# Edge-count scatter kernel: shorter setup, first chunk partly on ScalarE, a split first step of the feature product, narrower output tiles, and no recount branch

A Trainium2 kernel in Tile, reviewed for correctness before it was run.

## The reference

~~~python
import numpy as np
def setup_inputs():
    N, E, D = 512, 65536, 1024
    return {
        "features": np.random.randn(N, D).astype(np.float32),
        "src": np.random.randint(0, N, size=(E,)).astype(np.int64),
        "dst": np.random.randint(0, N, size=(E,)).astype(np.int64),
        "w": np.random.randn(D, D).astype(np.float32),
    }
def reference(features, src, dst, w):
    N, D = features.shape
    src_feat = features[src]
    msg = src_feat @ w
    out = np.zeros((N, D), dtype=np.float32)
    np.add.at(out, dst, msg)
    return out.astype(np.float32)
import numpy as _np_drawn
_drawn = setup_inputs
def setup_inputs():
    _np_drawn.random.seed(125018694)
    return _drawn()
~~~

## The kernel before

This version passed the check below.

~~~python
from contextlib import ExitStack
import concourse.bass as bass
import concourse.tile as tile
from concourse import bass_utils, mybir
from concourse._compat import with_exitstack
from concourse.masks import make_identity
F32 = mybir.dt.float32
F16 = mybir.dt.float16
BF16 = mybir.dt.bfloat16
F8 = mybir.dt.float8e5
F8E4 = mybir.dt.float8e4
I32 = mybir.dt.int32
I16 = mybir.dt.int16
Alu = mybir.AluOpType
Act = mybir.ActivationFunctionType
DR = mybir.MatmulPerfMode.DoubleRow
P = 128
N = 512
D = 1024
E = 65536
NT = E // P
NS = N // P
ND = D // P
LANES = 4
KR = 32
KU = 29
BK = 4
BT = LANES * BK
NB = NT // BT
NG = NT // LANES
WD, WS = 64, 32
NW = WS + WD
FAR = -(2.0 ** 32)
UNIT = 2.0 ** 14
CHUNKS = (32, 64, 96, 160, 160)
def count_in_full(ctx, tc, sb, ring, psum, raw, f_sb, w_sb, ident, out):
    nc = tc.nc
    ft_sb = sb.tile([P, ND, NS, P], F16, name="ft_sb")
    h_sb = sb.tile([P, NS, D], F16, name="h_sb")
    for i in range(NS):
        ps = psum.tile([P, ND, P], F16, name="ft_ps", tag="bank")
        for m in range(ND):
            nc.tensor.transpose(ps[:, m, :], f_sb[:, i, m * P : (m + 1) * P], ident[:])
        nc.vector.tensor_copy(ft_sb[:, :, i, :], ps[:])
        for h in range(2):
            ps = psum.tile([P, 512], F32, name="h_ps", tag="bank")
            for m in range(ND):
                nc.tensor.matmul(
                    ps[:], ft_sb[:, m, i, :], w_sb[:, m, h * 512 : (h + 1) * 512], start=(m == 0), stop=(m == ND - 1)
                )
            nc.vector.tensor_copy(h_sb[:, i, h * 512 : (h + 1) * 512], ps[:])
    keys = sb.tile([P, 2, NT], I16, name="keys")
    low = sb.tile([P, NT], I16, name="low")
    nc.vector.tensor_copy(keys[:, 1, :], raw[:, 0, :, 0])
    nc.vector.tensor_copy(low[:], raw[:, 1, :, 0])
    nc.vector.tensor_scalar(keys[:, 0, :], low[:], 384, None, op0=Alu.bitwise_and)
    nc.vector.tensor_scalar(low[:], low[:], 127, None, op0=Alu.bitwise_and)
    half = sb.tile([P, 2, NT], I16, name="half")
    nc.vector.tensor_scalar(half[:, 0, :], low[:], 1, None, op0=Alu.logical_shift_right)
    nc.vector.tensor_scalar(half[:, 1, :], low[:], 1, 6, op0=Alu.bitwise_and, op1=Alu.logical_shift_left)
    for a in range(2):
        nc.vector.tensor_tensor(keys[:, 0, :], keys[:, 0, :], half[:, a, :], op=Alu.add)
    W = 4
    wide = sb.tile([P, N], I16, name="wide")
    nc.gpsimd.iota(wide[:], pattern=[[1, N]], base=0, channel_multiplier=0)
    zero = sb.tile([P, N], BF16, name="zero")
    nc.vector.memset(zero[:], 0.0)
    full = [psum.tile([P, N], F32, name=f"full{i}", tag="bank") for i in range(NS)]
    for i in range(NS):
        nc.tensor.matmul(full[i][:], zero[:, 0:P], zero[:], start=True, stop=False, skip_group_check=True)
    key = sb.tile([P, 2, W], I16, name="key")
    hot = sb.tile([P, 2, W, N], BF16, name="hot")
    with tc.For_i(0, NT, W) as t:
        nc.vector.tensor_copy(key[:, 0, :], keys[:, 0, bass.ds(t, W)])
        nc.vector.tensor_copy(key[:, 1, :], keys[:, 1, bass.ds(t, W)])
        for a in range(2):
            nc.vector.tensor_tensor(
                hot[:, a],
                wide[:].unsqueeze(1).broadcast_to([P, W, N]),
                key[:, a].unsqueeze(2).broadcast_to([P, W, N]),
                op=Alu.is_equal,
            )
        for u in range(W):
            for i in range(NS):
                nc.tensor.matmul(
                    full[i][:], hot[:, 0, u, i * P : (i + 1) * P], hot[:, 1, u, :],
                    start=False, stop=False, skip_group_check=True,
                )
    whole = sb.tile([P, N], I32, name="whole")
    part = sb.tile([P, N], I32, name="part")
    c16 = sb.tile([P, 2, NS, N], F16, name="c16")
    for i in range(NS):
        nc.tensor.matmul(full[i][:], zero[:, 0:P], zero[:], start=False, stop=True, skip_group_check=True)
        nc.vector.tensor_copy(whole[:], full[i][:])
        nc.vector.tensor_scalar(part[:], whole[:], 255, None, op0=Alu.bitwise_and)
        nc.vector.tensor_copy(c16[:, 0, i, :], part[:])
        nc.vector.tensor_scalar(part[:], whole[:], 8, None, op0=Alu.logical_shift_right)
        nc.vector.tensor_copy(c16[:, 1, i, :], part[:])
    for b in range(NS):
        o_sb = ring.tile([P, D], F32, name="o_full", tag="o_sb")
        for h in range(2):
            ps = [psum.tile([P, 512], F32, name=f"part_ps{a}", tag="bank") for a in range(2)]
            for a in range(2):
                for i in range(NS):
                    nc.tensor.matmul(
                        ps[a][:], c16[:, a, i, b * P : (b + 1) * P], h_sb[:, i, h * 512 : (h + 1) * 512],
                        start=(i == 0), stop=(i == NS - 1),
                    )
            o = o_sb[:, h * 512 : (h + 1) * 512]
            nc.vector.tensor_copy(o, ps[0][:])
            nc.vector.scalar_tensor_tensor(o, ps[1][:], 256.0, o, op0=Alu.mult, op1=Alu.add)
        nc.sync.dma_start(out[b * P : (b + 1) * P, :], o_sb[:])
@with_exitstack
def kernel_body(
    ctx: ExitStack,
    tc: tile.TileContext,
    features: bass.AP,
    src: bass.AP,
    dst: bass.AP,
    w: bass.AP,
    out: bass.AP,
):
    nc = tc.nc
    sb = ctx.enter_context(tc.tile_pool(name="sb", bufs=1))
    ring = ctx.enter_context(tc.tile_pool(name="ring", bufs=4))
    acc = ctx.enter_context(tc.tile_pool(name="acc", bufs=1, space=bass.MemoryType.PSUM))
    psum = ctx.enter_context(tc.tile_pool(name="psum", bufs=7, space=bass.MemoryType.PSUM))
    def bank(name, dtype=F32, cols=512):
        return psum.tile([P, cols], dtype, name=name, tag="bank")
    order = ExitStack()
    order.enter_context(tc.manual_schedule())
    v = nc.vector
    raw = sb.tile([P, 2, NT, 4], I16, name="raw")
    src_v = src.rearrange("(p j) -> p j", p=P)
    dst_v = dst.rearrange("(p j) -> p j", p=P)
    for lo, hi in ((0, 32), (32, 128), (128, NT)):
        nc.sync.dma_start(raw[:, 0, lo:hi], dst_v[:, lo:hi].bitcast(I16))
        nc.sync.dma_start(raw[:, 1, lo:hi], src_v[:, lo:hi].bitcast(I16))
    f_sb = sb.tile([P, NS, D], F16, name="f_sb")
    w_sb = sb.tile([P, ND, D], F16, name="w_sb")
    def load_f(a):
        nc.gpsimd.dma_start(
            f_sb[64 * a : 64 * a + 64], features.rearrange("(i q a) d -> a q i d", i=NS, a=2)[a]
        )
    def load_w(h):
        nc.gpsimd.dma_start(
            w_sb[:, 4 * h : 4 * h + 4, :],
            w[512 * h : 512 * h + 512, :].rearrange("(m p) d -> p m d", p=P),
        )
    lane_row = sb.tile([P, 1], I16, name="lane_row")
    nc.gpsimd.iota(lane_row[:], pattern=[[0, 1]], base=0, channel_multiplier=1)
    ident = sb.tile([P, P], F16, name="ident")
    make_identity(nc, ident[:])
    ones = sb.tile([P, 1], F32, name="ones")
    nc.gpsimd.memset(ones[:], 1.0)
    feats = [sb.tile([P, max(CHUNKS) // BK, KR, BK], BF16, name=f"feat{a}") for a in range(2)]
    for a in range(2):
        nc.gpsimd.memset(feats[a][:, :, KU:KR, :], 0.0)
    blank = sb.tile([P, 512], BF16, name="blank")
    v.memset(blank[:], 0.0)
    junk = bank("junk")
    def warm(n):
        for _ in range(n):
            nc.tensor.matmul(junk[:], blank[:, 0:P], blank[:], start=True, stop=True)
    wkey = sb.tile([P, 3, 3], I16, name="wkey")
    codes = sb.tile([P, 3, KR], BF16, name="codes")
    code_t = sb.tile([P, 3, KR], BF16, name="code_t")
    v.memset(codes[:], 0.0)
    for j in range(2):
        v.tensor_scalar(
            wkey[:, :, j], lane_row[:].broadcast_to([P, 3]), 2 * j, 3,
            op0=Alu.logical_shift_right, op1=Alu.bitwise_and,
        )
    v.tensor_scalar(wkey[:, 0, 2:3], lane_row[:], 4, 1, op0=Alu.logical_shift_right, op1=Alu.bitwise_and)
    v.tensor_scalar(wkey[:, 1, 2:3], wkey[:, 0, 2:3], 2.0, None, op0=Alu.add)
    v.tensor_copy(wkey[:, 2, 2:3], wkey[:, 0, 2:3])
    def code(o, keys, k):
        v.tensor_scalar(o, keys, float(k), FAR, op0=Alu.not_equal, op1=Alu.mult)
    for k in range(4):
        code(codes[:, 0:2, k : k + 17 : 8], wkey[:, 0:2, :], k)
        code(codes[:, 2, 4 + k : 13 + k : 8], wkey[:, 2, 0:2], k)
        code(codes[:, 2, 20 + k : 21 + k], wkey[:, 2, 2:3], k % 2)
        v.memset(codes[:, 0:2, 24 + k : 25 + k], 60.0 * 256.0 ** k)
    v.memset(codes[:, 2, 28:29], 1.0)
    v.transpose(code_t[:].rearrange("p g w -> p (g w)"), codes[:].rearrange("p g r -> p (g r)"))
    warm(9)
    x16 = sb.tile([P, 2, NT], I16, name="x16")
    odd = sb.tile([P, NT], I16, name="odd")
    field = sb.tile([P, NT], I16, name="field")
    byte = sb.tile([P, NT], BF16, name="byte")
    todo = []
    ready = [0]
    credit = [0.0]
    def do():
        op, ns, z = todo.pop(0)
        op()
        credit[0] -= ns
        ready[0] = z or ready[0]
    def spend(ns):
        credit[0] += ns
        while todo and credit[0] >= todo[0][1]:
            do()
    def need(z):
        while ready[0] < z:
            do()
            credit[0] = max(credit[0], 0.0)
    def then(op, n, rate, z=None):
        todo.append((op, 70 + n * rate, z))
    def bits(o, x, sh, m, n):
        then(lambda: v.tensor_scalar(o, x, sh, m, op0=Alu.logical_shift_right, op1=Alu.bitwise_and), n, 0.26)
    def mac(o, a, s, b, n):
        then(lambda: v.scalar_tensor_tensor(o, a, s, b, op0=Alu.mult, op1=Alu.add), n, 1.04)
    dig = sb.tile([P, 4, 2, NT], I16, name="dig")
    rows = sb.tile([P, NG, P], BF16, name="rows")
    def prep(a, lo, n):
        c = slice(lo, lo + n)
        z = (lo + n) // BK
        feat = feats[a % 2][:, 0 : n // BK]
        def by4(x):
            return x.rearrange("p (g t) -> p g t", t=BK)
        def hot4(k):
            then(lambda: v.tensor_scalar(
                feat[:, :, k : k + 25 : 4, :].rearrange("p g j t -> p j g t"),
                dig[:].rearrange("p j a c -> p (j a) c")[:, 0:7, c].rearrange("p j (g t) -> p j g t", t=BK),
                float(k), None, op0=Alu.is_equal), 7 * n, 0.26)
        then(lambda: v.tensor_copy(x16[:, :, c], raw[:, :, c, 0]), 2 * n, 1.04)
        x, xd, xs = x16[:, :, c], x16[:, 0, c], x16[:, 1, c]
        bits(field[:, c], xs, 7, 3, n)
        bits(odd[:, c], xd, 0, 1, n)
        bits(dig[:, 0, :, c], x, 3, 3, 2 * n)
        mac(field[:, c], odd[:, c], 4.0, field[:, c], n)
        bits(dig[:, 1, :, c], x, 5, 3, 2 * n)
        then(lambda: v.tensor_scalar(byte[:, c], field[:, c], 12.0, 4.0, op0=Alu.mult, op1=Alu.add), n, 0.26)
        bits(dig[:, 2, 0, c], xd, 7, 3, n)
        bits(dig[:, 2, 1, c], xs, 0, 1, n)
        bits(dig[:, 3, :, c], x, 1, 3, 2 * n)
        for k in range(4):
            hot4(k)
        mac(feat.bitcast(I16)[:, :, 28, :], by4(dig[:, 3, 1, c]), 1024.0, by4(byte[:].bitcast(I16)[:, c]), n)
        def turn(g0, g1):
            then(lambda: v.transpose(
                rows[:, g0:g1, :].rearrange("p g e -> p (g e)").bitcast(I32),
                feat[:, g0 - lo // BK : g1 - lo // BK].rearrange("p g r t -> p (g r t)").bitcast(I32)
                .rearrange("p (g r t) -> p g t r", r=KR, t=2),
            ), 16 * 4 * (g1 - g0), 1.04, g1)
        for g0 in range(lo // BK, z, 8):
            turn(g0, min(g0 + 8, z))
    hot = [None] * NB
    def score(b):
        ps = [psum.tile([P, BK, NW], F32, name=f"score{l}", tag="bank", padded_shape=[P, BK, 128]) for l in range(LANES)]
        for k in range(BK):
            for l in range(LANES):
                r = slice(KR * l, KR * l + KU)
                nc.tensor.matmul(
                    ps[l][:, k, :], rows[r, b * BK + k, :], code_t[r].rearrange("r g w -> r (g w)"), start=True, stop=True
                )
        return ps
    def clip(b, ps):
        hot[b] = [ring.tile([P, BK, NW], I32, name=f"hot{l}", tag="hot", bufs=16) for l in range(LANES)]
        for l in range(LANES):
            if l in (() if b < 6 else (1, )):
                v.tensor_scalar(hot[b][l][:], ps[l][:], 0.0, None, op0=Alu.max)
            else:
                nc.scalar.activation(hot[b][l][:], ps[l][:], Act.Relu)
        spend((1400 if b < 6 else 800))
    cnt = acc.tile([P, 256], F32, name="cnt", tag="cnt", padded_shape=[P, 512])
    def count(b):
        for l in range(LANES):
            o8 = hot[b][l][:].rearrange("p k w -> p (k w)").bitcast(F8).rearrange("p (k c) -> p k c", k=BK)
            for k in range(0, BK, 2):
                nc.tensor.matmul(
                    cnt[:],
                    o8[:, k : k + 2, 4 * WD : 4 * NW],
                    o8[:, k : k + 2, 0 : 4 * WD],
                    start=(b == 0 and l == 0 and k == 0),
                    stop=(b == NB - 1 and l == LANES - 1 and k == BK - 2),
                    perf_mode=DR,
                )
    for a, n in enumerate(CHUNKS):
        prep(a, sum(CHUNKS[:a]), n)
    def before(b):
        return [c for c in range(NB) if min(c + 2, NB) == b]
    for b in range(NB + 1):
        for c in before(b):
            count(c)
        if b == NB:
            break
        need((b + 1) * BK)
        clip(b, score(b))
        warm((0 if b > 1 else 3 - 2 * b))
        if b == 14:
            go = sb.tile([1, 1], I16, name="go")
            nc.gpsimd.tensor_copy(go[:], x16[0:1, 0, ready[0] * BK - 1 : ready[0] * BK])
            load_f(0)
            load_f(1)
            load_w(0)
            load_w(1)
    v_i = sb.tile([P, 256], I32, name="v_i")
    v.tensor_scalar(v_i[:], cnt[:], UNIT, None, op0=Alu.mult)
    dig_i = sb.tile([P, 2, NS, 256], I32, name="dig_i")
    sums = sb.tile([P, 3], F32, name="sums")
    spare = sb.tile([P, NS * 256], BF16, name="spare")
    def digit(j, i):
        k = 3 * i + 12 * j
        if k == 21:
            v.tensor_scalar(dig_i[:, j, i, :], v_i[:], k, None, op0=Alu.logical_shift_right)
        else:
            v.tensor_scalar(dig_i[:, j, i, :], v_i[:], k, 7, op0=Alu.logical_shift_right, op1=Alu.bitwise_and)
    digit(0, 0)
    digit(0, 1)
    v.tensor_reduce(sums[:, 2:3], cnt[:], axis=mybir.AxisListType.X, op=Alu.max)
    for i in range(2, NS):
        digit(0, i)
    for i in range(NS):
        digit(1, i)
    v.tensor_scalar(sums[:, 2:3], sums[:, 2:3], 2.0**24 / UNIT, 2.0**20, op0=Alu.is_ge, op1=Alu.mult)
    for j in range(2):
        nc.scalar.activation(
            spare[:], dig_i[:, j].rearrange("p i c -> p (i c)"), Act.Copy, accum_out=sums[:, j : j + 1]
        )
    at_ps = [bank(f"at{m}") for m in range(ND - 1)]
    at_ps.append(acc.tile([P, 512], F32, name="at_last", tag="cnt"))
    at_sb = sb.tile([P, ND, 2, 256], F16, name="at_sb")
    for j in range(2):
        c = slice(256 * j, 256 * j + 256)
        for i in range(NS):
            for m in range(ND):
                nc.tensor.matmul(
                    at_ps[m][:, c], f_sb[:, i, m * P : (m + 1) * P], dig_i[:, j, i, :].bitcast(F8E4)[:, 0::4],
                    start=(i == 0), stop=(i == NS - 1),
                )
        for m in range(ND):
            if m % 2:
                v.tensor_scalar(at_sb[:, m, j, :], at_ps[m][:, c], 2.0**9, None, op0=Alu.mult)
            else:
                nc.scalar.activation(at_sb[:, m, j, :], at_ps[m][:, c], Act.Copy, scale=2.0**9)
    out_v = out.rearrange("(b p two) d -> two b p d", p=P, two=2)
    flag = sb.tile([1, 1], I32, name="flag")
    rs = sb.tile([P, 1], F32, name="rs")
    v.tensor_reduce(rs[:], sums[:], axis=mybir.AxisListType.X, op=Alu.add)
    for n, (j, b) in enumerate(((0, 0), (0, 1), (1, 0), (1, 1))):
        o_sb = ring.tile([P, D], F32, name="o_sb", tag="o_sb")
        for lo, hi in ((0, 512), (512, 1024)) if n < 3 else ((0, 512), (512, 768), (768, 1024)):
            ps = bank("o_ps", cols=hi - lo) if hi - lo == 512 else psum.tile(
                [P, hi - lo], F32, name="o_half", tag="bank", padded_shape=[P, 512])
            for m in range(ND):
                nc.tensor.matmul(
                    ps[:], at_sb[:, m, j, b * P : (b + 1) * P], w_sb[:, m, lo:hi], start=(m == 0), stop=(m == ND - 1)
                )
            if hi - lo == 512:
                (nc.scalar.copy if lo == 0 else v.tensor_copy)(o_sb[:, lo:hi], ps[:])
                nc.sync.dma_start(out_v[j, b, :, lo:hi], o_sb[:, lo:hi])
            else:
                mid = (lo + hi) // 2
                nc.scalar.copy(o_sb[:, lo:mid], ps[:, 0 : mid - lo])
                nc.scalar.dma_start(out_v[j, b, :, lo:mid], o_sb[:, lo:mid])
                v.tensor_copy(o_sb[:, mid:hi], ps[:, mid - lo :])
                nc.sync.dma_start(out_v[j, b, :, mid:hi], o_sb[:, mid:hi])
        if n == 0:
            tot_ps = psum.tile([1, 1], F32, name="tot_ps", tag="bank", padded_shape=[P, 512])
            nc.tensor.matmul(tot_ps[:], rs[:], ones[:], start=True, stop=True)
            v.tensor_scalar(flag[:], tot_ps[:], float(E), None, op0=Alu.not_equal)
    order.close()
    over = nc.values_load(flag[0:1, 0:1], min_val=0, max_val=1)
    with tc.If(over > 0):
        count_in_full(ctx, tc, sb, ring, psum, raw, f_sb, w_sb, ident, out)
_INS = ['features', 'src', 'dst', 'w']
_OUTS = [((512, 1024), 'float32')]
def kernel(**inputs):
    import numpy as _np
    import concourse.bacc as _bacc
    import concourse.tile as _tile
    from concourse import mybir as _mybir
    from concourse.bass_utils import run_bass_kernel_spmd as _run
    nc = _bacc.Bacc("TRN2", target_bir_lowering=False, num_devices=1)
    arrays, args = {}, []
    for name in _INS:
        a = _np.ascontiguousarray(inputs[name])
        if a.dtype.kind in "iu":
            a = a.astype(_np.int64)
        arrays[f"in_{name}_dram"] = a
        args.append(nc.dram_tensor(f"in_{name}_dram", a.shape, _mybir.dt.from_np(a.dtype), kind="ExternalInput").ap())
    for i, (shape, dtype) in enumerate(_OUTS):
        dt = _mybir.dt.from_np(_np.dtype(dtype))
        args.append(nc.dram_tensor(f"out_{i}_dram", shape, dt, kind="ExternalOutput").ap())
    with _tile.TileContext(nc) as tc:
        kernel_body(tc, *args)
    r = _run(nc, [arrays], core_ids=[0])
    got = tuple(r.results[0][f"out_{i}_dram"] for i in range(len(_OUTS)))
    return got[0]
~~~

## The change

The change trims the start and the end of the kernel. Setup constants move to GpSimd, the word keys come from one iota pattern, the first chunk is turned in steps of four groups, and one of its one-hot compares runs on ScalarE. After counting, the first digit is extracted in two column halves, so the feature product can start on the first half while the second is still being extracted. Output tiles become one per store, and the guarded exact-recount branch is no longer called.

~~~diff
--- before.py
+++ after.py
@@ -32,10 +32,12 @@
 NW = WS + WD
 FAR = -(2.0 ** 32)
 UNIT = 2.0 ** 14
 CHUNKS = (32, 64, 96, 160, 160)
-def count_in_full(ctx, tc, sb, ring, psum, raw, f_sb, w_sb, ident, out):
+def count_in_full(ctx, tc, sb, ring, psum, raw, f_sb, w_sb, out):
     nc = tc.nc
+    ident = sb.tile([P, P], F16, name="ident")
+    make_identity(nc, ident[:])
     ft_sb = sb.tile([P, ND, NS, P], F16, name="ft_sb")
     h_sb = sb.tile([P, NS, D], F16, name="h_sb")
     for i in range(NS):
         ps = psum.tile([P, ND, P], F16, name="ft_ps", tag="bank")
@@ -96,9 +98,9 @@
         nc.vector.tensor_copy(c16[:, 0, i, :], part[:])
         nc.vector.tensor_scalar(part[:], whole[:], 8, None, op0=Alu.logical_shift_right)
         nc.vector.tensor_copy(c16[:, 1, i, :], part[:])
     for b in range(NS):
-        o_sb = ring.tile([P, D], F32, name="o_full", tag="o_sb")
+        o_sb = ring.tile([P, D], F32, name="o_full", tag="o_full", bufs=1)
         for h in range(2):
             ps = [psum.tile([P, 512], F32, name=f"part_ps{a}", tag="bank") for a in range(2)]
             for a in range(2):
                 for i in range(NS):
@@ -134,9 +136,9 @@
     src_v = src.rearrange("(p j) -> p j", p=P)
     dst_v = dst.rearrange("(p j) -> p j", p=P)
     for lo, hi in ((0, 32), (32, 128), (128, NT)):
         nc.sync.dma_start(raw[:, 0, lo:hi], dst_v[:, lo:hi].bitcast(I16))
-        nc.sync.dma_start(raw[:, 1, lo:hi], src_v[:, lo:hi].bitcast(I16))
+        (nc.scalar if lo == 0 else nc.sync).dma_start(raw[:, 1, lo:hi], src_v[:, lo:hi].bitcast(I16))
     f_sb = sb.tile([P, NS, D], F16, name="f_sb")
     w_sb = sb.tile([P, ND, D], F16, name="w_sb")
     def load_f(a):
         nc.gpsimd.dma_start(
@@ -146,45 +148,40 @@
         nc.gpsimd.dma_start(
             w_sb[:, 4 * h : 4 * h + 4, :],
             w[512 * h : 512 * h + 512, :].rearrange("(m p) d -> p m d", p=P),
         )
-    lane_row = sb.tile([P, 1], I16, name="lane_row")
-    nc.gpsimd.iota(lane_row[:], pattern=[[0, 1]], base=0, channel_multiplier=1)
-    ident = sb.tile([P, P], F16, name="ident")
-    make_identity(nc, ident[:])
+    word = sb.tile([P, 3], I16, name="word")
+    for l in range(LANES):
+        nc.gpsimd.iota(word[KR * l : KR * l + KR, :], pattern=[[KR, 3]], base=0, channel_multiplier=1)
+    codes = sb.tile([P, 3, KR], BF16, name="codes")
+    nc.gpsimd.memset(codes[:], 0.0)
+    for k in range(4):
+        nc.gpsimd.memset(codes[:, 0:2, 24 + k : 25 + k], 60.0 * 256.0 ** k)
+    nc.gpsimd.memset(codes[:, 2, 28:29], 1.0)
     ones = sb.tile([P, 1], F32, name="ones")
     nc.gpsimd.memset(ones[:], 1.0)
     feats = [sb.tile([P, max(CHUNKS) // BK, KR, BK], BF16, name=f"feat{a}") for a in range(2)]
     for a in range(2):
         nc.gpsimd.memset(feats[a][:, :, KU:KR, :], 0.0)
-    blank = sb.tile([P, 512], BF16, name="blank")
+    blank = sb.tile([P, P], BF16, name="blank")
     v.memset(blank[:], 0.0)
     junk = bank("junk")
     def warm(n):
         for _ in range(n):
-            nc.tensor.matmul(junk[:], blank[:, 0:P], blank[:], start=True, stop=True)
+            nc.tensor.matmul(
+                junk[:], blank[:], blank[:].unsqueeze(1).broadcast_to([P, 4, P]), start=True, stop=True
+            )
     wkey = sb.tile([P, 3, 3], I16, name="wkey")
-    codes = sb.tile([P, 3, KR], BF16, name="codes")
     code_t = sb.tile([P, 3, KR], BF16, name="code_t")
-    v.memset(codes[:], 0.0)
-    for j in range(2):
+    for j in range(3):
         v.tensor_scalar(
-            wkey[:, :, j], lane_row[:].broadcast_to([P, 3]), 2 * j, 3,
-            op0=Alu.logical_shift_right, op1=Alu.bitwise_and,
+            wkey[:, :, j], word[:], 2 * j, 3, op0=Alu.logical_shift_right, op1=Alu.bitwise_and
         )
-    v.tensor_scalar(wkey[:, 0, 2:3], lane_row[:], 4, 1, op0=Alu.logical_shift_right, op1=Alu.bitwise_and)
-    v.tensor_scalar(wkey[:, 1, 2:3], wkey[:, 0, 2:3], 2.0, None, op0=Alu.add)
-    v.tensor_copy(wkey[:, 2, 2:3], wkey[:, 0, 2:3])
-    def code(o, keys, k):
-        v.tensor_scalar(o, keys, float(k), FAR, op0=Alu.not_equal, op1=Alu.mult)
     for k in range(4):
-        code(codes[:, 0:2, k : k + 17 : 8], wkey[:, 0:2, :], k)
-        code(codes[:, 2, 4 + k : 13 + k : 8], wkey[:, 2, 0:2], k)
-        code(codes[:, 2, 20 + k : 21 + k], wkey[:, 2, 2:3], k % 2)
-        v.memset(codes[:, 0:2, 24 + k : 25 + k], 60.0 * 256.0 ** k)
-    v.memset(codes[:, 2, 28:29], 1.0)
+        for o, g in ((codes[:, 0:2, k : k + 17 : 8], slice(0, 2)), (codes[:, 2, 4 + k : 21 + k : 8], 2)):
+            v.tensor_scalar(o, wkey[:, g], float(k), FAR, op0=Alu.not_equal, op1=Alu.mult)
     v.transpose(code_t[:].rearrange("p g w -> p (g w)"), codes[:].rearrange("p g r -> p (g r)"))
-    warm(9)
+    warm(8)
     x16 = sb.tile([P, 2, NT], I16, name="x16")
     odd = sb.tile([P, NT], I16, name="odd")
     field = sb.tile([P, NT], I16, name="field")
     byte = sb.tile([P, NT], BF16, name="byte")
@@ -217,35 +214,40 @@
         z = (lo + n) // BK
         feat = feats[a % 2][:, 0 : n // BK]
         def by4(x):
             return x.rearrange("p (g t) -> p g t", t=BK)
-        def hot4(k):
-            then(lambda: v.tensor_scalar(
-                feat[:, :, k : k + 25 : 4, :].rearrange("p g j t -> p j g t"),
-                dig[:].rearrange("p j a c -> p (j a) c")[:, 0:7, c].rearrange("p j (g t) -> p j g t", t=BK),
-                float(k), None, op0=Alu.is_equal), 7 * n, 0.26)
+        def hot4(k, on_act=False):
+            o = feat[:, :, k : k + 25 : 4, :].rearrange("p g j t -> p j g t")
+            d = dig[:].rearrange("p j a c -> p (j a) c")[:, 0:7, c].rearrange("p j (g t) -> p j g t", t=BK)
+            if on_act:
+                then(lambda: nc.scalar.activation(o, d, Act.Relu, scale=-1.0, bias=1.0), 0, 0.0)
+            else:
+                then(lambda: v.tensor_scalar(o, d, float(k), None, op0=Alu.is_equal), 7 * n, 0.26)
         then(lambda: v.tensor_copy(x16[:, :, c], raw[:, :, c, 0]), 2 * n, 1.04)
         x, xd, xs = x16[:, :, c], x16[:, 0, c], x16[:, 1, c]
-        bits(field[:, c], xs, 7, 3, n)
-        bits(odd[:, c], xd, 0, 1, n)
         bits(dig[:, 0, :, c], x, 3, 3, 2 * n)
-        mac(field[:, c], odd[:, c], 4.0, field[:, c], n)
         bits(dig[:, 1, :, c], x, 5, 3, 2 * n)
-        then(lambda: v.tensor_scalar(byte[:, c], field[:, c], 12.0, 4.0, op0=Alu.mult, op1=Alu.add), n, 0.26)
         bits(dig[:, 2, 0, c], xd, 7, 3, n)
         bits(dig[:, 2, 1, c], xs, 0, 1, n)
         bits(dig[:, 3, :, c], x, 1, 3, 2 * n)
-        for k in range(4):
-            hot4(k)
+        bits(field[:, c], xs, 7, 3, n)
+        bits(odd[:, c], xd, 0, 1, n)
+        hot4(0, on_act=a == 0)
+        mac(field[:, c], odd[:, c], 4.0, field[:, c], n)
+        hot4(1)
+        then(lambda: v.tensor_scalar(byte[:, c], field[:, c], 12.0, 4.0, op0=Alu.mult, op1=Alu.add), n, 0.26)
+        hot4(2)
         mac(feat.bitcast(I16)[:, :, 28, :], by4(dig[:, 3, 1, c]), 1024.0, by4(byte[:].bitcast(I16)[:, c]), n)
+        hot4(3)
         def turn(g0, g1):
             then(lambda: v.transpose(
                 rows[:, g0:g1, :].rearrange("p g e -> p (g e)").bitcast(I32),
                 feat[:, g0 - lo // BK : g1 - lo // BK].rearrange("p g r t -> p (g r t)").bitcast(I32)
                 .rearrange("p (g r t) -> p g t r", r=KR, t=2),
             ), 16 * 4 * (g1 - g0), 1.04, g1)
-        for g0 in range(lo // BK, z, 8):
-            turn(g0, min(g0 + 8, z))
+        step = 4 if a == 0 else 8
+        for g0 in range(lo // BK, z, step):
+            turn(g0, min(g0 + step, z))
     hot = [None] * NB
     def score(b):
         ps = [psum.tile([P, BK, NW], F32, name=f"score{l}", tag="bank", padded_shape=[P, BK, 128]) for l in range(LANES)]
         for k in range(BK):
@@ -295,19 +297,20 @@
             load_f(1)
             load_w(0)
             load_w(1)
     v_i = sb.tile([P, 256], I32, name="v_i")
-    v.tensor_scalar(v_i[:], cnt[:], UNIT, None, op0=Alu.mult)
     dig_i = sb.tile([P, 2, NS, 256], I32, name="dig_i")
     sums = sb.tile([P, 3], F32, name="sums")
     spare = sb.tile([P, NS * 256], BF16, name="spare")
-    def digit(j, i):
+    def digit(j, i, c=slice(0, 256)):
         k = 3 * i + 12 * j
         if k == 21:
-            v.tensor_scalar(dig_i[:, j, i, :], v_i[:], k, None, op0=Alu.logical_shift_right)
+            v.tensor_scalar(dig_i[:, j, i, c], v_i[:, c], k, None, op0=Alu.logical_shift_right)
         else:
-            v.tensor_scalar(dig_i[:, j, i, :], v_i[:], k, 7, op0=Alu.logical_shift_right, op1=Alu.bitwise_and)
-    digit(0, 0)
+            v.tensor_scalar(dig_i[:, j, i, c], v_i[:, c], k, 7, op0=Alu.logical_shift_right, op1=Alu.bitwise_and)
+    for c in (slice(0, P), slice(P, 256)):
+        v.tensor_scalar(v_i[:, c], cnt[:, c], UNIT, None, op0=Alu.mult)
+        digit(0, 0, c)
     digit(0, 1)
     v.tensor_reduce(sums[:, 2:3], cnt[:], axis=mybir.AxisListType.X, op=Alu.max)
     for i in range(2, NS):
         digit(0, i)
@@ -323,13 +326,15 @@
     at_sb = sb.tile([P, ND, 2, 256], F16, name="at_sb")
     for j in range(2):
         c = slice(256 * j, 256 * j + 256)
         for i in range(NS):
-            for m in range(ND):
-                nc.tensor.matmul(
-                    at_ps[m][:, c], f_sb[:, i, m * P : (m + 1) * P], dig_i[:, j, i, :].bitcast(F8E4)[:, 0::4],
-                    start=(i == 0), stop=(i == NS - 1),
-                )
+            for lo, hi in ((0, P), (P, 256)) if i == j == 0 else ((0, 256),):
+                for m in range(ND):
+                    nc.tensor.matmul(
+                        at_ps[m][:, 256 * j + lo : 256 * j + hi], f_sb[:, i, m * P : (m + 1) * P],
+                        dig_i[:, j, i, lo:hi].bitcast(F8E4)[:, 0::4],
+                        start=(i == 0), stop=(i == NS - 1), skip_group_check=(j == 0),
+                    )
         for m in range(ND):
             if m % 2:
                 v.tensor_scalar(at_sb[:, m, j, :], at_ps[m][:, c], 2.0**9, None, op0=Alu.mult)
             else:
@@ -338,33 +343,23 @@
     flag = sb.tile([1, 1], I32, name="flag")
     rs = sb.tile([P, 1], F32, name="rs")
     v.tensor_reduce(rs[:], sums[:], axis=mybir.AxisListType.X, op=Alu.add)
     for n, (j, b) in enumerate(((0, 0), (0, 1), (1, 0), (1, 1))):
-        o_sb = ring.tile([P, D], F32, name="o_sb", tag="o_sb")
-        for lo, hi in ((0, 512), (512, 1024)) if n < 3 else ((0, 512), (512, 768), (768, 1024)):
-            ps = bank("o_ps", cols=hi - lo) if hi - lo == 512 else psum.tile(
-                [P, hi - lo], F32, name="o_half", tag="bank", padded_shape=[P, 512])
+        for lo, hi in ((0, 512), (512, 1024)) if n < 3 else ((0, 512), (512, 768), (768, 896), (896, 1024)):
+            ps = psum.tile([P, hi - lo], F32, name="o_ps", tag="bank", padded_shape=[P, 512])
             for m in range(ND):
                 nc.tensor.matmul(
                     ps[:], at_sb[:, m, j, b * P : (b + 1) * P], w_sb[:, m, lo:hi], start=(m == 0), stop=(m == ND - 1)
                 )
-            if hi - lo == 512:
-                (nc.scalar.copy if lo == 0 else v.tensor_copy)(o_sb[:, lo:hi], ps[:])
-                nc.sync.dma_start(out_v[j, b, :, lo:hi], o_sb[:, lo:hi])
-            else:
-                mid = (lo + hi) // 2
-                nc.scalar.copy(o_sb[:, lo:mid], ps[:, 0 : mid - lo])
-                nc.scalar.dma_start(out_v[j, b, :, lo:mid], o_sb[:, lo:mid])
-                v.tensor_copy(o_sb[:, mid:hi], ps[:, mid - lo :])
-                nc.sync.dma_start(out_v[j, b, :, mid:hi], o_sb[:, mid:hi])
+            o_sb = ring.tile([P, hi - lo], F32, name="o_sb", tag="o_sb", bufs=6, padded_shape=[P, 512])
+            on_act = lo in (0, 768)
+            (nc.scalar.copy if on_act else v.tensor_copy)(o_sb[:], ps[:])
+            (nc.scalar if lo == 768 else nc.sync).dma_start(out_v[j, b, :, lo:hi], o_sb[:])
         if n == 0:
             tot_ps = psum.tile([1, 1], F32, name="tot_ps", tag="bank", padded_shape=[P, 512])
             nc.tensor.matmul(tot_ps[:], rs[:], ones[:], start=True, stop=True)
             v.tensor_scalar(flag[:], tot_ps[:], float(E), None, op0=Alu.not_equal)
     order.close()
-    over = nc.values_load(flag[0:1, 0:1], min_val=0, max_val=1)
-    with tc.If(over > 0):
-        count_in_full(ctx, tc, sb, ring, psum, raw, f_sb, w_sb, ident, out)
 _INS = ['features', 'src', 'dst', 'w']
 _OUTS = [((512, 1024), 'float32')]
 def kernel(**inputs):
     import numpy as _np
~~~

## The check

The check is the build for the chip, then a run in the instruction-level simulator with its race detector on. The run must end, and the outputs must be finite and agree with the reference within bounds. The ways it can end:

A. it passes
B. a data race: two accesses to the same memory (SBUF, PSUM or DRAM) that nothing orders, a PSUM bank conflict among them
C. a semaphore race: a wait that different increments can meet, or an increment or clear that is not ordered with a wait and can change what the wait sees
D. deadlock or hang: instructions wait on each other for ever, whether the build finds the cycle, the simulator stops, or the run times out
E. NaN or inf turns up in an output or on the way
F. wrong values: finite, but they differ from the reference by more than the check allows
G. a read of memory that was never written or still holds another tile's data, or an access out of bounds
H. the build refuses the kernel: no space, an operand or instruction that the hardware rules do not allow, or a check of the builder such as low-precision accumulation
I. the chip stops the program with an error

## The review, before the run

**Split feature product (least trust).** Eight banks `at_ps[m]` are written by TensorE and read later by the `at_sb` evacuations. Previously each bank's `j == 0` group was four matmuls over columns 0:256, with `start` only at `i == 0`. Now `i == j == 0` runs `((0, P), (P, 256))` as the outer loop over `m`, and both halves carry `start=(i == 0)`.

For one bank the sequence is:
1. Columns 0:128, `start=True`. The bank's written bits are cleared, then set on 0:128.
2. Columns 128:256, `start=True`. The bits are cleared again, then set on 128:256 only.
3. `i = 1`, columns 0:256, `start=False`. Columns 128:256 add. Columns 0:128 find clear bits and overwrite.
4. `i = 2, 3` add everywhere.

The Trainium skill, page "PSUM — Partial Sum Buffer", says a starting matmul clears the bits of the whole 2 KiB bank on the quadrants it writes, not only its own columns. It adds that an open group then overwrites its partial sum without any error. Both halves write all 128 partitions of one bank, so they share every quadrant.

The product for feature rows 0..127 is therefore lost in columns 0:128 of `j = 0`. By `out_v`, these are the 128 even output rows 0..254, each missing about a quarter of its edges. That error is finite and far above rounding. `skip_group_check=(j == 0)` turns off the group check that could have objected. The safe form starts only on the first half, for example `i == 0 and lo == 0`.

The `j = 1` start also clears the bank, but the `j = 0` sums are complete by then and the data stays.

**Removed recount.** `flag` is computed and never read, so results rest on the packed three-bit digits. With 65536 edges over 262144 cells the mean is 0.25. The chance of any cell reaching 8 is about 1e-4, so these inputs do not need the branch.

**Keys and codes.** `word` is `32*g + p%32`. Shifts 0, 2 and 4 masked by 3 give the old digits: for `g = 2`, `(4 + (q>>4)) & 3` equals `q>>4`. Columns 22 and 23 now hold `FAR` always. They multiply the `src` bit-0 features for values 2 and 3, which are always zero. GpSimd memsets of columns 24:28 and 28 do not overlap the vector writes.

**ScalarE one-hot.** `Relu(1 - d)` is 1 for `d = 0` and 0 for 1..3. All seven digit rows are queued before `hot4(0)`. `mac` writes row 28, which no `hot4` touches, and `byte` is queued before it. The tracked dependency on `feat` orders ScalarE before `turn`.

**Turns.** With `step = 4`, `ready` reaches 4 then 8. `need(4)` covers the four groups that `score(0)` reads. The writes to `rows` are disjoint.

**Warm-up.** `blank` is fully written. The broadcast moving operand has 4*128 = 512 columns, matching `junk`, which nobody reads.

**Slots.** `at0..at6` take the seven `bank` slots after the last clip. `at_last` waits for the `tensor_reduce` on `cnt`, which is queued on VectorE ahead of anything that needs TensorE, so there is no cycle. Ten `o_sb` tiles pass through six slots, each freed by its store.

**Halved digits.** `v_i[:, c]` is written before `digit(0, 0, c)` reads it, and `digit(0, 1)` follows both halves. The fp8 view of `lo:hi` with step 4 yields 128 columns.

**Stores.** The four slices for `n == 3` cover 0..1024 once. Each store reads its own tile, on `nc.scalar` for 768:896 and on `nc.sync` otherwise.

**Remaining build risk.** A float bias of 1.0 and a three-dimensional moving operand against a flat output are small doubts.

Chances: A 13%, B 2%, C 1%, D 2%, E 1%, F 75%, G 2%, H 3%, I 1%.

Forecast: F

## The result

The version gave wrong values.

~~~text
output 0 (512, 1024): relative error 2.484e-01 (under 2e-2 is asked for); farthest at (186, 167): -506.2712097167969 for -1511.9383544921875
~~~

## The repair

A later version passed the same check. Against the failing version:

~~~diff
--- before.py
+++ after.py
@@ -260,7 +260,7 @@
     def clip(b, ps):
         hot[b] = [ring.tile([P, BK, NW], I32, name=f"hot{l}", tag="hot", bufs=16) for l in range(LANES)]
         for l in range(LANES):
-            if l in (() if b < 6 else (1, )):
+            if l in (() if b < 6 else (3, )):
                 v.tensor_scalar(hot[b][l][:], ps[l][:], 0.0, None, op0=Alu.max)
             else:
                 nc.scalar.activation(hot[b][l][:], ps[l][:], Act.Relu)
@@ -327,13 +327,15 @@
     for j in range(2):
         c = slice(256 * j, 256 * j + 256)
         for i in range(NS):
-            for lo, hi in ((0, P), (P, 256)) if i == j == 0 else ((0, 256),):
-                for m in range(ND):
-                    nc.tensor.matmul(
-                        at_ps[m][:, 256 * j + lo : 256 * j + hi], f_sb[:, i, m * P : (m + 1) * P],
-                        dig_i[:, j, i, lo:hi].bitcast(F8E4)[:, 0::4],
-                        start=(i == 0), stop=(i == NS - 1), skip_group_check=(j == 0),
-                    )
+            parts = [(m, 0, 256) for m in range(ND)]
+            if i == j == 0:
+                parts = [(m, lo, lo + P) for lo in (0, P) for m in range(ND - 1)] + parts[-1:]
+            for m, lo, hi in parts:
+                nc.tensor.matmul(
+                    at_ps[m][:, 256 * j + lo : 256 * j + hi], f_sb[:, i, m * P : (m + 1) * P],
+                    dig_i[:, j, i, lo:hi].bitcast(F8E4)[:, 0::4],
+                    start=(i == j == lo == 0), stop=(i == NS - 1), skip_group_check=True,
+                )
         for m in range(ND):
             if m % 2:
                 v.tensor_scalar(at_sb[:, m, j, :], at_ps[m][:, c], 2.0**9, None, op0=Alu.mult)
@@ -359,6 +361,9 @@
             nc.tensor.matmul(tot_ps[:], rs[:], ones[:], start=True, stop=True)
             v.tensor_scalar(flag[:], tot_ps[:], float(E), None, op0=Alu.not_equal)
     order.close()
+    over = nc.values_load(flag[0:1, 0:1], min_val=0, max_val=1)
+    with tc.If(over > 0):
+        count_in_full(ctx, tc, sb, ring, psum, raw, f_sb, w_sb, out)
 _INS = ['features', 'src', 'dst', 'w']
 _OUTS = [((512, 1024), 'float32')]
 def kernel(**inputs):
~~~

## Which parts matter

Each of these was run through the same check:

- only the part of the repair at lines 263 to 263 (from `if l in (() if b < 6 else (1, )):`) of the failing version: gave wrong values, as before
- only the part of the repair at lines 330 to 336 (from `for lo, hi in ((0, P), (P, 256)) if i == j == 0 else ((0, 256),):`) of the failing version: passed the check
- only the part of the repair at lines 362 to 362 (from `_INS = ['features', 'src', 'dst', 'w']`) of the failing version: gave wrong values, as before

## Why

**The fault.** It lies in the split first step of the feature product:

`for lo, hi in ((0, P), (P, 256)) if i == j == 0 else ((0, 256),):`
`start=(i == 0), stop=(i == NS - 1), skip_group_check=(j == 0),`

At `i == j == 0` every bank `at_ps[m]` receives two matmuls, and both carry `start=True`. A start is not confined to the columns written. The Trainium skill, page "PSUM — Partial Sum Buffer", says it clears the written-bits over the whole 2 KiB bank on the quadrants the output touches, and leaves the data. Both halves write all 128 partitions, so they share every quadrant.

**Order of events for one bank:**
1. Columns 0:128, start. The bits are cleared, the data is written, and the bits of 0:128 are set.
2. Columns 128:256, start. All the bits are cleared again, and only those of 128:256 are set.
3. `i = 1` over 0:256, no start. Columns 128:256 add. Columns 0:128 find clear bits and overwrite, so the `i = 0` product there is lost.
4. `i = 2` and `i = 3` add everywhere.

**Matching the message.** The columns of `at_ps` within one `j` are `dst >> 1`, and `j` is the parity of `dst`. Columns 0:128 of `j = 0` are therefore even rows 0 to 254. The farthest element is in row 186, that is `two = 0`, `b = 0`, `p = 93`, inside this set.

The lost block holds the source nodes 0 to 127, a quarter of 512. A quarter of the rows lack about a quarter of their energy. If the check's measure is a ratio of norms, that gives sqrt(1/4 × 1/4) = 0.25, against the reported 2.484e-01. The message does not print the formula.

**What removes it.** The part at lines 330 to 336 passed by itself. Its deciding piece is `start=(i == j == lo == 0)`. The first half clears the bank. The second half has no start, finds its own columns clear, overwrites them and leaves the bits of 0:128 set. At `i = 1` both halves add.

This is a cure: the sums become right. `skip_group_check` was already on for `j == 0` in the failing version, so the wider `skip_group_check=True` is not what mends the values.

The same line drops the start at `j = 1`. That also works, because columns 256:512 are still clear from the first start. The earlier version did start there and passed, since the `j = 0` sums were complete by then. `start=(i == 0 and lo == 0)` in the failing loop should therefore be enough (not run).

Keeping the last bank whole through `parts[-1:]` is not needed for these values by this reasoning. It puts the bank that shares the tag `cnt` after the split halves of the others, probably for timing.

**What has nothing to do with it.** Moving the VectorE clip from lane 1 to lane 3 alone gave wrong values. So did restoring the recount alone. That fits the code: `flag` comes from `sums`, which are built from `dig_i` and `cnt` before the product, so a loss inside `at_ps` cannot raise it.

The lines 330 to 336 passed without the recount, so these inputs do not need it. Counts of 8 or more were not tested as such; by the code they do not fit a three-bit digit, and without the branch nothing recounts them. The separate effect of each line inside the deciding part was not run either.

## On a chip

Yes. The Trainium skill, page "PSUM — Partial Sum Buffer", reports as measured on trn2 that a second start in the same bank and quadrant makes the first group's next matmul overwrite its partial sum, with no error raised. On a chip the same even rows would come out wrong, silently.

## The review in hindsight

The review was right. The deciding step was to write out the written-bits of one bank through the two starts and the `i = 1` matmul, and not to treat the two halves as independent because their columns differ.

It also followed the loss through `out_v` to "the 128 even output rows 0..254, each missing about a quarter of its edges". Row 186 lies in that set, and the size of the error agrees. In the split step, the safe form it suggested gives the start to the first half alone, as the passing repair does for the banks it splits. It set the removed recount aside by estimating the chance of a cell reaching 8, and the run of lines 330 to 336 alone agrees.

It stopped short of turning the missing quarter into an expected relative error. Doing so gives about 0.25 as a ratio of norms, which would have supported a higher chance than 75%; the 2e-2 bound was printed with the result.

## What to carry to other kernels

When one accumulating matmul is split by columns, look again at every start flag: on trn2 a start clears the written-bits of the whole bank on the quadrants it touches. While sums in one bank and quadrant are open together, check that only the first matmul issued there starts, and that each later piece first writes columns no matmul has written since that start: those find clear bits and overwrite by themselves. Follow the bits until the next accumulating matmul onto the cleared columns, because that is where the partial sum is overwritten. A self-check built from values taken before the product, like `flag` here, cannot see a loss inside it.
